# A change to a kernel

A Trainium2 kernel in raw Bass. Each change is traced through the code before it is run; then its result is given, and at the end why.

## The inputs

From the reference program:

~~~python
D_MODEL = 2048
BATCH = 1
SEQ = 256
DEPTH = 2
MEM_LEN = 256
EPS = 1e-6
ROPE_THETA = 10000.0
POOL_WINDOWS = (2, 4, 8, 16)
POOL_GROUPS = len(POOL_WINDOWS)
POOL_GC = D_MODEL // POOL_GROUPS
N_HEADS = 16
HEAD_DIM = D_MODEL // N_HEADS
IDX_HEADS = 16
IDX_DIM = 64
TOPK_MAX = 256
Q_BLOCK = 128
X_HEADS = 4
X_HEAD_DIM = 128
FFN_HIDDEN = ((8 * D_MODEL + 3 * 256 - 1) // (3 * 256)) * 256
ATTN_SPLITS = (N_HEADS * HEAD_DIM, HEAD_DIM, HEAD_DIM, IDX_HEADS * IDX_DIM, IDX_DIM, IDX_HEADS)
ATTN_IN = sum(ATTN_SPLITS)
N_POOL_LAYERS = (DEPTH + 1) // 2
N_ATTN_LAYERS = DEPTH // 2
HEAD_DIM_2 = 64
HALF_DIM = HEAD_DIM_2 // 2
N_MIXERS = 4
N_HEADS_PER_MIXER = 8
MIX_WIDTH = N_MIXERS * N_HEADS_PER_MIXER * HEAD_DIM_2
IN_COLS = 4 * MIX_WIDTH + N_HEADS_PER_MIXER
N_QK_NORMED = 3
RMS_EPS = 1e-6
DILATED_SEGMENTS = ((128, 1), (512, 4), (2048, 16))
MOBA_BLOCK = 256
MOBA_TOPK = 3
MOBA_Q_CHUNK = 64
NEG = -1e30
SCALE = HEAD_DIM_2 ** -0.5
_drawn_inputs = setup_inputs
def setup_inputs(seed=0):
    out = dict(first_inputs(seed))
    for name, value in second_inputs(seed + 1).items():
        if name != "x":
            out[name + "_2"] = value
    return out
def setup_inputs(seed=0):
    import zlib
    import numpy as np
    out = dict(_drawn_inputs(seed))
    spreads = {}
    factors = {'norm_xattn': 7.207,
     'norm_memory': 5.672,
     'norm_gain_2': 4.979,
     'q_norm_gain_2': 8.0,
     'k_norm_gain_2': 8.0}
    for name, (base, spread) in spreads.items():
        noise = np.random.default_rng([zlib.crc32(name.encode()), seed]).standard_normal(out[name].shape)
        drawn = base * np.exp(spread * noise) if base else spread * noise
        out[name] = jnp.asarray(drawn.astype(out[name].dtype))
    for name, factor in factors.items():
        out[name] = (out[name] * factor).astype(out[name].dtype)
    return out
~~~

## The kernel

This version passes the check below. Parts that the changes do not touch are left out, as marked.

~~~python
import numpy as np
import concourse.bass as bass
from concourse import mybir
from concourse.alu_op_type import AluOpType as ALU
from contextlib import ExitStack
F32 = mybir.dt.float32
F32R = mybir.dt.float32r
I32 = mybir.dt.int32
ACT = mybir.ActivationFunctionType
AX = mybir.AxisListType
P = 128
SEQ = 256
TB = SEQ // P
# ... lines 14 to 28 left out
GAINS = ("mix0", "mix1", "xattn0", "xattn1", "ffn0", "ffn1", "mem", "in0", "in1", "final")
# ... lines 30 to 37 left out
def program(nc, a):
    ctx = ExitStack()
    with ctx:
# ... lines 41 to 62 left out
        U = top[0]
# ... lines 64 to 70 left out
        xkv = at("xkv", [TB, 1024], U + 45056)
# ... lines 72 to 82 left out
        kiT = at("kiT", [SEQ], U + 29696)
# ... lines 84 to 88 left out
        SCR = U + 65536
# ... lines 90 to 94 left out
        qkT = at("qkT", [2, 4, SEQ], SCR + 16384)
        tmpA = at("tmpA", [2048], SCR)
        tmpB = at("tmpB", [2048], SCR + 8192)
        qiT = at("qiT", [8, SEQ], SCR + 8192)
# ... lines 99 to 146 left out
        ixr = at("ixr", [2, 4, SEQ], U + 57344)
# ... lines 148 to 150 left out
        ps = ctx.enter_context(nc.psum_tensor("ps", [P, 8, 512], F32))
# ... lines 152 to 166 left out
        kv_in = sem("kv_in")
# ... lines 168 to 183 left out
        t_lo_done = sem("t_lo_done")
# ... lines 185 to 191 left out
        qt_done = sem("qt_done")
        qt_copied = sem("qt_copied")
# ... lines 194 to 207 left out
        ix_done = sem("ix_done")
        ix_relu = sem("ix_relu")
# ... lines 210 to 239 left out
        YT = KT + 12
# ... lines 241 to 265 left out
        for name in ("xq0", "k1", "aq", "xq1", "v1", "rest0", "rest1"):
            ROWS[name] = n_rows
            n_rows += L[name].per_pair
        ROWS_HALF = dict(xq0=(0,), k1=(1,), aq=(1, 0, 1, 0), xq1=(1,), v1=(0,), rest0=(0,) * NREST, rest1=(0,) * NREST)
# ... lines 270 to 370 left out
        def pe_linear(pe, name, hi, lo, ready, ready0, mid=None, turned=None, unroll=False, rows=0,
                      rows_at=0, begin=None):
            li = L[name]
            def body(i):
                for t, (b, j) in enumerate(units_of(name, i)):
# ... lines 376 to 387 left out
                        if name == LAST and i == li.pairs - 1 and b == 1 and j == li.units - 1:
                            pe.wait_ge(w_lo_done, us + 1 + i * li.body)
                            for tb in range(TB):
                                out = ps[:, 2 * half + tb, 0:li.width]
                                for kk in range(UK):
                                    w = slice(kk * li.width, (kk + 1) * li.width)
                                    for lhs in (hi, lo):
# ... lines 395 to 400 left out
                        for kk in range(UK):
                            c = kk * li.width
                            for tb in range(TB):
                                if rows and i == 0 and b == rows_at and j == 0 and kk == 0:
                                    pe.wait_ge(row_free[tb], rows)
                                for part, lhs in enumerate((hi, lo)):
# ... lines 407 to 425 left out
        def pe_rows(pe, name, hi, lo, ready=None, ready0=None, mid=None, begin=None):
# ... lines 427 to 433 left out
            for e in range(li.per_pair):
# ... lines 435 to 438 left out
                for j in range(li.units):
# ... lines 440 to 449 left out
                    for tb in range(TB):
# ... lines 451 to 454 left out
                        for kk in range(UK):
                            k = UK * j + kk
                            for part, lhs in enumerate((hi, lo)):
# ... lines 458 to 489 left out
        def dve_rows(dve, name, mid=None, first=None):
            li = L[name]
            for t in range(li.body):
                if first:
                    first(t)
                dve_split(dve, li.u0 + t)
                if mid:
                    mid(t)
                pay("dve", t % li.units)
        def in_rest(l, c):
            return ROWS[f"rest{l}"] + REST.index(c) + 1
# ... lines 501 to 515 left out
        NORMS = ["mem", "mix0", "xattn0", "ffn0", "mix1", "xattn1", "ffn1", "final", "in0", "in1"]
        X_AT = dict(xattn0="xq0", ffn0="fin0", mix1="akv", xattn1="xq1", ffn1="fin1", final="qk0", in1="qk1")
# ... lines 518 to 520 left out
        def act_norm_steps(act, name, src):
            n = NORMS.index(name)
            def squares(h):
# ... lines 524 to 533 left out
                out = junk1 if name == "xattn1" else junk
# ... lines 535 to 538 left out
            at_ = dict(mem=(5, 6, 7), mix0=(1, 2, 4), xattn0=(1, 2, 4), xattn1=(1, 2, 4), final=(1, 2, 3),
# ... lines 540 to 551 left out
        def dve_norm_steps(dve, name):
            n = NORMS.index(name)
# ... lines 554 to 597 left out
        for n_, nxt in (("pool", "xattn0"), ("xo0", "ffn0"), ("fout0", "mix1"), ("aout", "xattn1"), ("xo1", "ffn1"),
# ... lines 599 to 602 left out
        TS = {}
        t_total = 0
        for n_, chunks in (("mem", 8), ("mix0", 8), ("xattn0", 8), ("ffn0", 8), ("mix1", 8),
                           ("xattn1", 8), ("ffn1", 8), ("final", 8), ("y0", 8), ("in1", 8),
                           ("y1", 8)):
            TS[n_] = (t_total, chunks)
            t_total += chunks
        TSY = dict(y0=1, y1=2)
        def pe_turn(pe, name, src, ready, count, pool=False, part=None):
            t0, chunks = TS[name]
            pe.wait_ge(ready, count)
            for c in range(*(part or (chunks,))):
                if src is pall and c == 6:
                    pe.wait_ge(y_last, TSY[name])
                if t0 + c >= 4:
                    pe.wait_ge(t_lo_done, t0 + c - 3)
# ... lines 619 to 638 left out
        def act_turn(act, name, gain=None, hi=None, k_off=0, part=None):
            t0, chunks = TS[name]
# ... lines 641 to 643 left out
            for c in range(*(part or (chunks,))):
                act.wait_ge(t_done, t0 + c + 1)
# ... lines 646 to 650 left out
                g = GAINS.index(gain)
# ... lines 652 to 655 left out
        def dve_turn(dve, name, gain=None, hi=None, lo=None, k_off=0, part=None):
            t0, chunks = TS[name]
            hi, lo = (actT_hi, actT_lo) if hi is None else (hi, lo)
            for c in range(*(part or (chunks,))):
                dve.wait_ge(t_hi_done, t0 + c + 1)
                k = 2 * c + k_off
                if gain is None:
                    nc.vector.tensor_tensor(lo[:, k:k + 2], ps[:, 4 + c % 4].rearrange("p (k t) -> p k t", k=2),
                                            hi[:, k:k + 2].bitcast(F32), ALU.subtract).then_inc(t_lo_done, 1)
                    continue
                g = GAINS.index(gain)
                for kk in range(2):
                    ins = nc.vector.scalar_tensor_tensor(
                        out=lo[:, k + kk], in0=ps[:, 4 + c % 4, kk * SEQ:(kk + 1) * SEQ],
                        scalar=gcols[:, g, 2 * c + kk:2 * c + kk + 1],
                        in1=hi[:, k + kk].bitcast(F32), op0=ALU.mult, op1=ALU.subtract)
                ins.then_inc(t_lo_done, 1)
        def block_no(name, i, b):
            return b if name == "pool" else 2 * i + b
        def pe_turn_x(pe, name, turned, i, b):
            t0 = TS[turned][0]
# ... lines 677 to 679 left out
            if isinstance(e, int) and e < 2:
                if t0 >= 1:
                    pe.wait_ge(t_lo_done, t0)
            else:
                pe.wait_ge(t_lo_done, t0 + 2 * e - (2 if not isinstance(e, int) else 2))
# ... lines 685 to 691 left out
        def gain_of(turned, e, k):
            if turned == "final":
                return fing[:, bass.ds(4 * e + k, 1)]
            return gcols[:, GAINS.index(turned), bass.ds(4 * e + k, 1)]
# ... lines 696 to 699 left out
        def act_turn_x(act, name, turned, i, b):
            t0 = TS[turned][0]
            e = block_no(name, i, b)
            for c in range(2):
                act.wait_ge(t_done, t0 + 2 * e + c + 1)
# ... lines 705 to 710 left out
        def dve_turn_x(dve, name, turned, i, b):
            t0 = TS[turned][0]
            e = block_no(name, i, b)
            for c in range(2):
                dve.wait_ge(t_hi_done, t0 + 2 * e + c + 1)
                for kk in range(2):
                    k = 2 * c + kk
                    hi, lo = x_home(turned, 4 * e + k)
                    ins = nc.vector.scalar_tensor_tensor(
                        out=lo, in0=ps[:, 4 + 2 * (b % 2) + c, kk * SEQ:(kk + 1) * SEQ], scalar=gain_of(turned, e, k),
                        in1=hi.bitcast(F32),
                        op0=ALU.mult, op1=ALU.subtract)
                ins.then_inc(t_lo_done, 1)
# ... lines 724 to 741 left out
        def ready_of(name):
            return lambda b, j: TS[name][0] + (2 * b if name == "mix0" else 0) + j + 1
# ... lines 744 to 765 left out
        def dve_add_out(dve, name, turned, mid=None, begin=None):
# ... lines 767 to 787 left out
        def act_beside_add(act, name, turned, mid=None):
# ... lines 789 to 818 left out
        def pe_ffn(pe, l):
            li = L[f"fin{l}"]
            h0 = NH * l
            def body(i, first):
                for b in range(2):
# ... lines 824 to 833 left out
                    for j in range(li.units):
# ... lines 835 to 837 left out
                        if first and b == 0:
                            pe.wait_ge(t_lo_done, TS[f"ffn{l}"][0] + j + 1)
# ... lines 840 to 942 left out
        SLOT = (0, 2, 1, 3)
        def pe_job(pe, job, psum=0):
            n = job["n"]
            if "nat" in job:
                pe.wait_ge(*job["nat"])
            if n >= 1 and "alone" not in job:
                pe.wait_ge(qt_copied, n)
            if "turned" in job:
                pe.wait_ge(q_turned, job["turned"])
            for t, (src, col) in enumerate(job["src"]):
                mm = nc.tensor.transpose(ps[:, psum + col // 512, col % 512:col % 512 + P], src, ident[:])
            mm.then_inc(qt_done, 1)
        def act_job(act, job, psum=0):
            act.wait_ge(qt_done, job["n"] + 1)
            w = job["width"]
            src = ps[:, psum:psum + 2].rearrange("p b n -> p (b n)")[:, 0:w] if w > 512 else ps[:, psum, 0:w]
            if len(job["dst"].shape) == 3:
                src = src.rearrange("p (h n) -> p h n", h=job["dst"].shape[1])
            nc.scalar.activation(job["dst"], src, ACT.Copy).then_inc(qt_copied, 1)
        def pe_scores(pe, un):
            n, nk = un["n"], un["keys"]
            pe.wait_ge(qt_copied, un["jobs"])
# ... lines 965 to 967 left out
            for h in range(4):
                o = ps[:, b0 + SLOT[h] // 2, (SLOT[h] % 2) * SEQ:(SLOT[h] % 2) * SEQ + nk]
                if un["row"] is not None:
                    if h == 0:
                        pe.wait_ge(ncum_done, un["rown"])
                    nc.tensor.matmul(o, un["row"][h], ncum[h % 2 * 64:h % 2 * 64 + 40, 0:nk], start=(h < 2), stop=False)
            for h in range(4):
                o = ps[:, b0 + SLOT[h] // 2, (SLOT[h] % 2) * SEQ:(SLOT[h] % 2) * SEQ + nk]
# ... lines 976 to 978 left out
        def scores_ps(nk, b0=2):
            return ps[:, b0:b0 + 2].rearrange("p b (h n) -> p (b h) n", h=2)[:, :, 0:nk]
        def dve_scores(dve, un):
            n, nk = un["n"], un["keys"]
# ... lines 983 to 985 left out
            out = S(n)[:, :, 0:nk]
            m = un["mask"].rearrange("p (o n) -> p o n", o=1).broadcast_to([P, 4, nk])
            nc.vector.scalar_tensor_tensor(out=out, in0=scores_ps(nk, un.get("bank", 2)), scalar=un["scale"], in1=m,
# ... lines 989 to 994 left out
            vlink(nc.vector.tensor_reduce(nmx[:, n % 3], scores_ps(SEQ, un["bank"]), AX.X, ALU.max, negate=True))
# ... lines 996 to 1002 left out
                ins = nc.scalar.activation(S(n)[:, s], scores_ps(SEQ, un["bank"])[:, s], ACT.Exp, scale=un["scale"],
                                           bias=nmx[:, n % 3, s:s + 1], accum_out=sums[:, n % 4, s:s + 1])
# ... lines 1005 to 1007 left out
        def act_exp(act, un):
            n, nk = un["n"], un["keys"]
            act.wait_ge(mx_done, n + 1)
            for h in range(4):
                s = SLOT[h]
                at_ = s if un["turned_out"] else h
                ins = nc.scalar.activation(S(n)[:, s, 0:nk], S(n)[:, s, 0:nk], ACT.Exp,
                                           bias=nmx[:, n % 3, s:s + 1], accum_out=sums[:, n % 4, at_:at_ + 1])
            ins.then_inc(p_done, 1)
        def dve_shares(dve, un):
            n, nk = un["n"], un["keys"]
            dve.wait_ge(p_done, n + 1)
            vlink(nc.vector.reciprocal(rsum[:, n % 2], sums[:, n % 4]))
            r = rsum[:, n % 2].rearrange("p (h o) -> p h o", o=1).broadcast_to([P, 4, nk])
            nc.vector.tensor_tensor(S(n)[:, :, 0:nk], S(n)[:, :, 0:nk], r, ALU.mult).then_inc(shares_done, 1)
        def pe_probs(pe, un, psum=4):
# ... lines 1024 to 1030 left out
            for h in range(4):
                for kb in range(nb):
                    t = kb * 4 + h
                    mm = nc.tensor.transpose(ps[:, psum + t // 4, (t % 4) * P:(t % 4 + 1) * P],
                                             S(n)[:, SLOT[h], kb * P:(kb + 1) * P], ident[:])
            mm.then_inc(pt_done, 1)
        def act_probs(act, un, psum=4):
# ... lines 1038 to 1041 left out
            src = ps[:, psum:psum + nb]
# ... lines 1043 to 1104 left out
        def dve_turned_out(dve, un):
            dve.wait_ge(yv_hi_done, un["n_of_kind"] + 1)
            nc.vector.tensor_tensor(un["lo"], out_ps(un), un["hi"].bitcast(F32), ALU.subtract).then_inc(yv_lo_done, 1)
# ... lines 1108 to 1113 left out
        def pe_dsa(pe, pos_):
            units = stages["dsa"]
            for n, un in enumerate(units):
                if pos_ == DSA_JOB[n]:
                    pe.wait_ge(ix_relu, 8)
# ... lines 1119 to 1123 left out
                    pe_job(pe, un["new"][0], psum=4)
            for n, un in enumerate(units):
# ... lines 1126 to 1130 left out
                if pos_ == DSA_TURNED[n]:
                    pe.wait_ge(qt_copied, units[sum(j <= pos_ for j in DSA_JOB) - 1]["jobs"])
# ... lines 1133 to 1137 left out
        def act_dsa(act, pos_):
            for n, un in enumerate(stages["dsa"]):
                if pos_ == DSA_JOB[n]:
                    act_job(act, un["new"][0], psum=4)
            for n, un in enumerate(stages["dsa"]):
# ... lines 1143 to 1148 left out
        def dve_dsa_scores(dve, pos_):
            for n, un in enumerate(stages["dsa"]):
                if pos_ == DSA_SCORED[n] and n != 1:
                    dve_scores(dve, un)
        def dve_dsa(dve, pos_):
            if pos_ == DSA_SCORED[1]:
                dve_scores(dve, stages["dsa"][1])
            for n, un in enumerate(stages["dsa"]):
# ... lines 1157 to 1166 left out
        def xattn_units(l):
            jq_src = ([(xq[:, h, k * P:(k + 1) * P], k * SEQ + h * P) for k in range(4) for h in range(TB)],
                      flat(qkT[:, 0]), 1024)
            jk = new_job([(xkv[:, h, k * P:(k + 1) * P], k * SEQ + h * P) for k in range(4) for h in range(TB)],
                         flat(qkT[:, 1]), 1024)
# ... lines 1172 to 1174 left out
            for tb in range(TB):
                out.append(new_unit(True, keys=SEQ, jobs=JN[0], keys_job=jk, new=[jq] if tb == 0 else [], row=None,
                                    q=[qkT[:, 0, h, tb * P:(tb + 1) * P] for h in range(4)],
                                    k=[qkT[:, 1, h, :] for h in range(4)], mask=None, scale=P ** -0.5,
                                    bank=(2 * l, 6)[tb], beside=tb,
                                    v=lambda h, kb: xkv[:, kb, 512 + h * P:512 + (h + 1) * P],
                                    heads=(2 * tb, 2 * tb + 1),
                                    hi=hidT_hi[:, YT + 2 * tb:YT + 2 * tb + 2],
                                    lo=hidT_hi[:, YT + 4 + 2 * tb:YT + 6 + 2 * tb]))
# ... lines 1184 to 1186 left out
        def dsa_jobs():
            def qi_job(r):
                return new_job([(ain[:, h, QI0 + k * P:QI0 + (k + 1) * P], (k % 4) * SEQ + h * P)
                                for k in range(4 * r, 4 * r + 4) for h in range(TB)],
                               flat(qiT[:, 4 * r:4 * r + 4]), 1024)
            jobs = [qi_job(0), new_job([(kidup[:, h, :], h * P) for h in range(TB)], kiT[:], SEQ),
# ... lines 1193 to 1196 left out
        def dsa_units():
            out = []
            for g in range(4):
                for tb in range(TB):
                    job = new_job([(ain[:, tb, (4 * g + k) * P:(4 * g + k + 1) * P], k * P) for k in range(4)],
                                  qkT[:, g % 2, :, tb * P:(tb + 1) * P], 512)
                    job["turned"] = 2 * g + tb + 1
                    nk = (tb + 1) * P
                    out.append(new_unit(True, keys=nk, jobs=job["n"] + 1, new=[job], row=None, bank=DSA_BANK[2 * g + tb],
                                        q=[qkT[:, g % 2, h, tb * P:(tb + 1) * P] for h in range(4)],
                                        k=[kT[:, 0:nk]] * 4, mask=selmask[:, tb, 0:nk], scale=P ** -0.5,
                                        v=lambda kb: ain[:, kb, V0:V0 + P],
                                        hi=ainT_hi[:, tb, 4 * g * P:(4 * g + 4) * P]
                                        .rearrange("p (h t) -> p h t", h=4), lo=ayT_lo[g][:, tb]))
# ... lines 1211 to 1213 left out
        def pair_job(m, g):
# ... lines 1215 to 1223 left out
            job["dst"] = flat(qkT[:, job["buf"]])
# ... lines 1225 to 1227 left out
        def dve_job_quarter(dve, l, job, a):
            m, g = job["of"]
            if a == (3 if m == 3 else 0):
                dve.wait_ge(qt_copied, job["n"])
# ... lines 1232 to 1236 left out
            for f in range(4):
                for r in range(2):
                    ins = nc.vector.transpose(
                        qkT[32 * f:32 * f + 32, job["buf"], 2 * r:2 * r + 2].rearrange("p k (h t) -> p h k t", h=TB)
# ... lines 1241 to 1243 left out
                    if a == 3 and f == 3:
                        ins.then_inc((qt_done, qt_copied)[r], 1)
        def head_ops(buf, which, h, lo, hi):
            return qkT[(h % 2) * 64:(h % 2) * 64 + 64, buf, 2 * which + h // 2, lo:hi]
        def mixer_units(l):
            out = []
            for t, (m, mask) in enumerate(((0, dilated), (2, causal), (3, causal))):
                if m == 3:
                    stages[f"s{l}"] = [pair_job(1, g) for g in range(2)]
                for g in range(2):
                    job = pair_job(m, g)
                    job["nat"] = (normed, 3 * l + 3) if m == 3 else (m_turned, 2 * l + t + 1)
                    for tb in range(TB):
                        nk = (tb + 1) * P
# ... lines 1258 to 1262 left out
                        out.append(new_unit(False, keys=nk, hd=64, jobs=job["n"] + 1, new=[job] if tb == 0 else [],
                                        bank=(4, 2)[tb], beside=tb, row=row, vals=in_rest(l, 8 + m), rown=l + 1,
                                        q=[head_ops(job["buf"], 0, h, tb * P, (tb + 1) * P) for h in range(4)],
                                        k=[head_ops(job["buf"], 1, h, 0, nk) for h in range(4)],
                                        mask=mask[:, tb, 0:nk], scale=0.125, m=m, t=t, g=g, tb=tb, group=GN[0],
# ... lines 1268 to 1272 left out
        stages = {}
        stages["x0"] = xattn_units(0)
        stages["dj"] = dsa_jobs()
        stages["ix_end"] = JN[0]
        stages["dsa"] = dsa_units()
        stages["x1"] = xattn_units(1)
        for l in range(2):
            stages[f"m{l}"] = mixer_units(l)
# ... lines 1281 to 1284 left out
        def pe_stick_z(pe, l, q):
            g, p, _, _, _ = piece(q)
            buf = stages[f"s{l}"][g]["buf"]
            if q == 0:
                pe.wait_ge(qt_copied, stages[f"s{l}"][1]["n"] + 1)
# ... lines 1290 to 1317 left out
        def pe_stick(pe, l, pos_):
# ... lines 1319 to 1321 left out
            if pos_ == 45:
                pe.wait_ge(o_done, stages[f"m{l}"][7]["group"] + 1)
            if pos_ == 55:
                pe.wait_ge(row_free[1], in_rest(l, 9))
            for step, q in steps.get(pos_, []):
                step(pe, l, q)
        def dve_stick(dve, l, pos_):
            def scores(q):
                g, p, Z, W, _ = piece(q)
                dve.wait_ge(st_z, 4 * l + q + 1)
                m = strictT[:].rearrange("p (o n) -> p o n", o=1).broadcast_to([P, 2, 384])
                vlink(nc.vector.scalar_tensor_tensor(out=Z, in0=ps[:, 4 + p:6 + p, 0:384], scalar=0.125, in1=m,
                                                     op0=ALU.mult, op1=ALU.add))
                nc.vector.scalar_tensor_tensor(out=W, in0=Z, scalar=-1.0, in1=Z, op0=ALU.mult,
                                               op1=ALU.min).then_inc(st_neg, 1)
            def softplus(q):
                g, p, Z, W, _ = piece(q)
                dve.wait_ge(st_ln, 4 * l + q + 1)
                nc.vector.scalar_tensor_tensor(out=W, in0=Z, scalar=0.0, in1=W, op0=ALU.max,
                                               op1=ALU.add).then_inc(st_sp, 1)
            def weights(q):
                g, p, Z, W, _ = piece(q)
                dve.wait_ge(st_r, 4 * l + q + 1)
                nc.vector.tensor_tensor(Z, Z, ps[:, 2:4, 0:384], ALU.subtract).then_inc(st_d, 1)
            def out(q):
                g, p, Z, W, c0 = piece(q)
                dve.wait_ge(st_o, 4 * l + q + 1)
                nc.vector.tensor_copy(out_home(1)[:, q], ps[:, 4 + p, 0:SEQ]).then_inc(y_st, 1)
            steps = {45: [(scores, 0)], 46: [(scores, 1)], 48: [(softplus, 0)], 49: [(softplus, 1)], 50: [(weights, 0)],
                     52: [(weights, 1)], 55: [(out, 0), (out, 1)], 57: [(scores, 2)], 58: [(scores, 3)],
                     60: [(softplus, 2)], 61: [(softplus, 3)], 62: [(weights, 2)], 64: [(weights, 3)],
                     67: [(out, 2), (out, 3)]}
            for step, q in steps.get(pos_, []):
                step(q)
        def act_stick(act, l, pos_):
            def power(q):
                g, p, Z, W, _ = piece(q)
                act.wait_ge(st_neg, 4 * l + q + 1)
                nc.scalar.activation(W, W, ACT.Exp).then_inc(st_exp, 1)
            def logs(q):
                g, p, Z, W, _ = piece(q)
                act.wait_ge(st_exp, 4 * l + q + 1)
                nc.scalar.activation(W, W, ACT.Ln, bias=1.0).then_inc(st_ln, 1)
            def weights(q):
                g, p, Z, W, _ = piece(q)
                act.wait_ge(st_d, 4 * l + q + 1)
                nc.scalar.activation(Z, Z, ACT.Exp).then_inc(st_a, 1)
            steps = {46: [(power, 0)], 47: [(power, 1), (logs, 0)], 48: [(logs, 1)], 51: [(weights, 0)], 53: [(weights, 1)],
                     58: [(power, 2)], 59: [(power, 3), (logs, 2)], 60: [(logs, 3)], 63: [(weights, 2)],
                     65: [(weights, 3)]}
            for step, q in steps.get(pos_, []):
                step(q)
# ... lines 1374 to 1387 stand in the diff
                pe.wait_ge(row_free[1], ROWS[f"xq{l}"] + 1)
                pe_job(pe, units[0]["new"][0], psum=4)
            for t, un in enumerate(units):
                if pos_ == 1 + t:
                    pe_scores(pe, un)
                if pos_ == 3 + 2 * t:
                    pe_probs(pe, un)
            if pos_ == 6 and l == 0:
                pe_cross_values(pe, units)
        def act_cross(act, l, pos_):
            units = stages[f"x{l}"]
            if pos_ == 0:
                act_job(act, units[0]["new"][0], psum=4)
            if pos_ == 1:
                act_cross_exp(act, units[0])
            if pos_ == 2:
                act_cross_exp(act, units[1])
                act_probs(act, units[0])
            if pos_ == 5:
                act_probs(act, units[1])
            if pos_ == 6 + l:
                for un in units:
                    act_turned_out(act, un)
        def dve_cross(dve, l, pos_):
            units = stages[f"x{l}"]
            for t, un in enumerate(units):
                if pos_ == 1 + t:
                    dve_cross_max(dve, un)
                    dve_shares(dve, un)
                if pos_ == 6 + l:
                    dve_turned_out(dve, un)
        def pe_mixers(pe, l, pos_):
            units = stages[f"m{l}"]
            if pos_ == SCORED[0] - 2:
                pe.wait_ge(proj_done, PROJ[f"qk{l}"])
                pe.wait_ge(ncum_done, l + 1)
            if pos_ == SCORED[8] - 2:
                pe.wait_ge(y_st, 4 * l + 4)
            if pos_ + 2 in SCORED:
                n = SCORED.index(pos_ + 2)
                for job in units[n]["new"]:
                    if job["of"] in JOB_QUARTERS:
                        continue
                    if n:
                        pe.wait_ge(pt_copied, units[n]["n"] - 1)
                    pe_job(pe, job, psum=4)
            if pos_ in SCORED[::2]:
                n = SCORED.index(pos_)
# ... lines 1436 to 1439 left out
            if pos_ - 3 in SCORED:
                n = SCORED.index(pos_ - 3)
                after = units[n + (n % 8 != 7 and n != 11)]
                if (after["m"], after["g"]) not in JOB_QUARTERS:
                    pe.wait_ge(qt_copied, after["jobs"])
                pe_probs(pe, units[n])
            if pos_ - 4 in SCORED:
                un = units[SCORED.index(pos_ - 4)]
# ... lines 1448 to 1450 left out
            if pos_ in Y_TURNS:
                t = Y_TURNS.index(pos_)
# ... lines 1453 to 1457 left out
        def dve_y(dve, l, t):
            b = 4 + 2 * t % 4
            dve.wait_ge(t_done, TS[f"y{l}"][0] + 2 * t + 2)
# ... lines 1461 to 1465 left out
        def dve_y_low(dve, l, t):
            dve.wait_ge(t_hi_done, TS[f"y{l}"][0] + 2 * t + 2)
            nc.vector.tensor_tensor(yT_lo[:, 4 * t:4 * t + 4], yT_raw[:, 4 * t:4 * t + 4],
                                    yT_hi[:, 4 * t:4 * t + 4].bitcast(F32), ALU.subtract).then_inc(t_lo_done, 2)
        Y_TURNS = (90, 92, 94)
        def act_mixers(act, l, pos_):
            units = stages[f"m{l}"]
            if pos_ + 2 in SCORED:
                for job in units[SCORED.index(pos_ + 2)]["new"]:
                    if job["of"] not in JOB_QUARTERS:
                        act_job(act, job, psum=4)
            if pos_ in EXPONENTS:
                act_exp(act, units[EXPONENTS.index(pos_)])
            if pos_ - 3 in SCORED:
                act_probs(act, units[SCORED.index(pos_ - 3)])
            if pos_ - 1 in Y_TURNS:
                act_y(act, l, Y_TURNS.index(pos_ - 1))
        def dve_mixers_scores(dve, l, pos_):
            if pos_ in SCORED:
                dve_scores(dve, stages[f"m{l}"][SCORED.index(pos_)])
        def dve_mixers(dve, l, pos_):
            units = stages[f"m{l}"]
            for job in [un["new"][0] for un in units[::2]] + stages[f"s{l}"]:
                quarters = JOB_QUARTERS.get(job["of"], ())
                if pos_ in quarters:
                    dve_job_quarter(dve, l, job, quarters.index(pos_))
            if pos_ - 4 in SCORED:
                dve_out(dve, units[SCORED.index(pos_ - 4)])
            if pos_ in Y_TURNS:
                dve_y(dve, l, Y_TURNS.index(pos_))
            if pos_ - 1 in Y_TURNS:
                dve_y_low(dve, l, Y_TURNS.index(pos_ - 1))
        def pool_gate(pool, l):
            for t, m in enumerate((0, 2)):
                pool.wait_ge(row_free[1], in_rest(l, 12 + m))
                pool.wait_ge(o_done, stages[f"m{l}"][4 * t + 3]["group"] + 1)
# ... lines 1502 to 1506 left out
        def dve_gate(dve, l):
            dve.wait_ge(row_free[1], in_rest(l, 15))
            dve.wait_ge(o_done, stages[f"m{l}"][-1]["group"] + 1)
# ... lines 1510 to 1535 left out
            mark(eng.tensor_tensor(t1, t1, tb_, ALU.subtract))
            link(eng.tensor_tensor(t2, t2, ta, ALU.add))
            yield
        def over_heads(table, heads, width):
            return table.rearrange("p (o n) -> p o n", o=1).broadcast_to([P, heads, width])
        def rope_heads(t, c0, heads, hd, cos, sin, tmp=(tmpA, tmpB), halves=range(TB), **engine):
            for tb in halves:
                v = t[:, tb, c0:c0 + heads * hd].rearrange("p (h d) -> p h d", h=heads)
                n = heads * hd // 2
                ta = tmp[0][:, 0:n].rearrange("p (h d) -> p h d", h=heads)
                tc_ = tmp[1][:, 0:n].rearrange("p (h d) -> p h d", h=heads)
                yield from rope(v[:, :, 0:hd // 2], v[:, :, hd // 2:hd], over_heads(cos(tb), heads, hd // 2),
                                over_heads(sin(tb), heads, hd // 2), ta, tc_, **engine)
        TWO_PI = 2 * np.pi
        C1 = 6.28125
        C2 = float(np.float32(np.round((TWO_PI - C1) * 2 ** 20) / 2 ** 20))
        C3 = float(TWO_PI - C1 - C2)
        MAGIC = 1.5 * 2 ** 23
        PI_MAX = 3.1415925
        def dve_angles(dve):
            dve.wait_ge(angles_in, 32)
            vlink(nc.vector.tensor_copy(posf[:], pos[:]))
            for tb in range(TB):
                vlink(nc.vector.tensor_scalar(ang[:, tb], inv[:], posf[:, tb:tb + 1], None, ALU.mult))
            vlink(nc.vector.tensor_scalar(rnd[:], ang[:], 1 / TWO_PI, MAGIC, ALU.mult, ALU.add))
            vlink(nc.vector.tensor_scalar(rnd[:], rnd[:], -MAGIC, None, ALU.add))
            for c in (C1, C2, C3):
                vlink(nc.vector.scalar_tensor_tensor(out=ang[:], in0=rnd[:], scalar=-c, in1=ang[:], op0=ALU.mult,
                                                     op1=ALU.add))
            nc.vector.tensor_scalar(ang[:], ang[:], PI_MAX, -PI_MAX, ALU.min, ALU.max).then_inc(ang_done, 1)
        def act_angles(act):
            act.wait_ge(ang_done, 1)
            nc.scalar.activation(sinT[:], ang[:], ACT.Sin)
            nc.scalar.activation(cosT[:], ang[:], ACT.Sin, scale=0.5).then_inc(sin_done, 1)
        def dve_cosines(dve):
            dve.wait_ge(sin_done, 1)
            vlink(nc.vector.tensor_tensor(cosT[:], cosT[:], cosT[:], ALU.mult))
            vlink(nc.vector.tensor_scalar(cosT[:], cosT[:], -2.0, 1.0, ALU.mult, ALU.add))
        def cos_of(lo, hi):
            return lambda tb: cosT[:, tb, lo:hi]
        def sin_of(lo, hi):
            return lambda tb: sinT[:, tb, lo:hi]
        def dsa_index_in(dve):
            dve.wait_ge(proj_done, PROJ["akv_end"])
            yield from rope_heads(ain, KI0, 1, 64, cos_of(64, 96), sin_of(64, 96), (tmpA, tmpA[:, 1024:2048]))
            for q in range(2):
                vmark(nc.vector.tensor_copy(kidup[:, :, q * 64:(q + 1) * 64], ain[:, :, KI0:KI0 + 64]))
            vmark(nc.vector.memset(zero[:], 0.0))
            vlink(nc.vector.tensor_scalar(wis[:], ain[:, :, WI0:WI0 + 16], 1.0 / 32, None, ALU.mult))
# ... lines 1585 to 1606 stand in the diff
            if IX_AT <= pos_ < IX_AT + 8:
                t = pos_ - IX_AT
                nk = (t // 4 + 1) * P
# ... lines 1610 to 1618 stand in the diff
            if not IX_AT <= pos_ < IX_AT + 8:
                return
            t = pos_ - IX_AT
            tb, g = t // 4, t % 4
            nk = (tb + 1) * P
            dve.wait_ge(ix_relu, t + 1)
            for h in range(4):
                w = wis[:, tb, 4 * g + h:4 * g + h + 1]
                first = zero[:, 0:nk] if g == 0 and h == 0 else isc[:, tb, 0:nk]
                ins = nc.vector.scalar_tensor_tensor(out=isc[:, tb, 0:nk], in0=ixr[:, t % 2, SLOT[h], 0:nk], scalar=w,
                                                     in1=first, op0=ALU.mult, op1=ALU.add)
                if h < 3:
                    vlink(ins)
            ins.then_inc(ix_added, 1)
            dve.wait_ge(ix_added, t + 1)
        def dsa_select(dve):
            for tb in range(TB):
                nk = (tb + 1) * P
                sc = isc[:, tb, 0:nk]
                vlink(nc.vector.tensor_tensor(sc, sc, causal[:, tb, 0:nk], ALU.add))
                for q in range(TOPK // 8):
                    src = sc if q == 0 else isw[:, 0:nk]
                    vlink(nc.vector.max(mx8[:], src))
                    vlink(nc.vector.match_replace(isw[:, 0:nk], mx8[:], src, TAKEN))
                    yield
                vlink(nc.vector.tensor_scalar(isw[:, 0:nk], isw[:, 0:nk], TAKEN / 2, NEG, ALU.is_gt, ALU.mult))
                vlink(nc.vector.tensor_tensor(selmask[:, tb, 0:nk], isw[:, 0:nk], causal[:, tb, 0:nk], ALU.add))
                yield
        SELECTED = {11: 2, 12: 2, 13: 2, 14: 2, 15: 1, 16: 1, 17: 2, 18: 1, 19: 2, 20: 1, 21: 2}
        def pool_queries(pool):
            def turn(c0, heads, hd, lo, hi, halves=range(TB)):
                for _ in rope_heads(ain, c0, heads, hd, cos_of(lo, hi), sin_of(lo, hi), (ropeA, ropeB), halves,
                                    eng=nc.gpsimd, mark=plink, link=plink):
                    pass
            pool.wait_ge(acc_free[0], half0["akv"][0] + 1)
            turn(K0, 1, P, 0, 64)
            turn(QI0, 4, 64, 64, 96)
            pool.sem_inc(i_turned, 1)
            pool.wait_ge(acc_free[1], half0["akv"][1] + 1)
            turn(QI0 + 256, 8, 64, 64, 96)
            pool.sem_inc(i_turned, 1)
            pool.wait_ge(proj_done, PROJ["akv_end"])
            turn(QI0 + 768, 4, 64, 64, 96)
            pool.sem_inc(i_turned, 1)
            pool.wait_ge(ix_added, 8)
            for g in range(4):
                for tb in range(TB):
                    pool.wait_ge(row_free[tb], ROWS["aq"] + g + 1)
                    turn(4 * g * P, 4, P, 0, 64, (tb,))
# ... lines 1668 to 1821 left out
        def _(pool):
# ... lines 1823 to 1835 left out
            for q in range(4):
                for h, t in enumerate((actT_hi, actT_lo)):
                    pool.wait_ge(w_used, L["xq0"].u0 + 4 * q + 2 * h)
                    pool.wait_ge(t_lo_done, TS["mem"][0] + 8)
# ... lines 1840 to 1846 left out
            pool.dma_start(xkv[:, :, 0:512], k_dram).then_inc(kv_in, 16)
# ... lines 1848 to 1853 left out
            for q in range(4):
                pool.wait_ge(w_used, L["xq1"].u0 + 3 * q)
# ... lines 1856 to 1873 left out
        def _(pe):
# ... lines 1875 to 1884 left out
            pe_linear(pe, "kv0", *xT, t_lo_done, ready_of("mem"))
# ... lines 1886 to 1889 left out
            pe_linear(pe, "pool", tiles(hidT_hi, YT), tiles(hidT_lo, YT), t_lo_done, ready_of("mix0"), turned="xattn0",
                      mid=in_pool_pe)
            pe_rows(pe, "xq0", tiles(hidT_hi, YT), tiles(hidT_lo, YT), t_lo_done, ready_of("xattn0"),
                    mid=lambda pos_: pe_keys_job(pe, 0, pos_))
            pe_rows(pe, "k1", *xT, mid=lambda pos_: pe_cross(pe, 0, pos_))
            def xo_ffn(l):
                v0 = stages[f"x{l}"][0]["n_of_kind"]
# ... lines 1897 to 1902 left out
            def xattn1():
                pe_rows(pe, "xq1", *xT, t_lo_done, ready_of("xattn1"), mid=lambda pos_: pe_keys_job(pe, 1, pos_))
                pe_rows(pe, "v1", tiles(memT_hi), memT_low, mid=lambda pos_: pe_cross(pe, 1, pos_))
                pe_cross_values(pe, stages["x1"], ROWS["v1"] + 1)
                xo_ffn(1)
            pe.wait_ge(consts_in, 16 * len(CONSTS))
            pe_linear(pe, "akv", *xT, t_lo_done, ready_of("mix1"))
            pe_linear(pe, "akv_end", *xT, t_lo_done, ready_of("mix1"))
            dsa = stages["dsa"]
# ... lines 1912 to 1917 left out
            pe_rows(pe, "aq", *xT, t_lo_done, ready_of("mix1"), mid=in_aq_pe, begin=aq_begin)
# ... lines 1919 to 1923 left out
            y0 = stages["dsa"][0]["n_of_kind"]
# ... lines 1925 to 1928 left out
            pe_linear(pe, "aout", y_hi, y_lo, yv_lo_done, lambda b, j: y0 + 2 * (j // 2 + 1), turned="xattn1",
                      mid=lambda i, b, j: pe_dsa(pe, 32 + 16 * i + 8 * b + j), begin=aout_begin)
            xattn1()
            for l in range(2):
                turned = ("final", "in1")[l]
                ready = ready_of(turned)
                pe_linear(pe, f"qk{l}", *xT, t_lo_done, ready, unroll=True,
# ... lines 1936 to 1940 left out
                last_unit = stages[f"m{l}"][-1]["group"]
                owed["pe"].append((1, lambda l=l, n=last_unit: pe_turn(pe, f"y{l}", pall, o_done, n + 1, part=(6, 8))))
                pe_linear(pe, f"out{l}", tiles(yT_hi), tiles(yT_lo), t_lo_done, ready_of(f"y{l}"), rows=ROWS[f"rest{l}"] + NREST,
                          turned="in1" if l == 0 else None)
        @block.scalar
        def _(act):
# ... lines 1947 to 1963 left out
            copy_values = act_copy_out(act, "kv0", lambda i, b: xkv[:, :, b * CB:(b + 1) * CB], rmem, RSTD["mem"],
# ... lines 1965 to 1981 left out
            def xattn1():
                owed["act"] += act_norm_steps(act, "xattn1", x)
                act_rows(act, "xq1", lambda e: xq, rx, RSTD["xattn1"], mid=lambda pos_: act_keys_job(act, 1, pos_))
                act_rows(act, "v1", lambda e: xkv[:, :, 512:1024], rmem, RSTD["mem"],
# ... lines 1986 to 1997 left out
            act_beside_add(act, "aout", "xattn1", lambda i, b, j: act_dsa(act, 32 + 16 * i + 8 * b + j))
            xattn1()
# ... lines 2000 to 2015 left out
                    if pos_ == 60:
                        act_heads(act, l, 2)
                act_rows(act, f"rest{l}", lambda e: pall[:, REST[e]], rx, RSTD[f"in{l}"],
                         lambda e: ACT.Silu if REST[e] >= 12 else ACT.Copy, mid=in_rest_act)
                owed["act"].append((2, lambda l=l: act_y(act, l, 3)))
                if l == 0:
                    act_beside_add(act, "out0", "in1")
                else:
                    split_turns(act, act_split, "out1")
        @block.vector
        def _(dve):
            nc.vector.memset(warm[:], 0.0).then_inc(warm_set, 1)
            dve.wait_ge(gcols_in, 16)
            dve_turn(dve, "mem", "mem", part=(0, 1))
            dve_split(dve, 0, first=True)
            dve_turn(dve, "mem", "mem", part=(1, 2))
            dve_split(dve, 1, first=True)
            dve_split(dve, 2, first=True)
            dve_turn(dve, "mem", "mem", part=(2, 4))
            dve_split(dve, 3, first=True)
            nc.vector.tensor_tensor(fing[:], gcols[:, GAINS.index("final")], gcols[:, GAINS.index("in0")], ALU.mult)\
                .then_inc(fing_done, 1)
            dve.wait_ge(ident_in, 16)
            vlink(nc.vector.tensor_copy(sel[0:104], ident[0:104, 104:112]))
            for r in range(0, 104, 32):
                vmark(nc.vector.tensor_copy(sel[r:r + 8], ident[r:r + 8, r:r + 8]))
            owed["dve"] += [(1, lambda: dve_turn(dve, "mem", "mem", part=(4, 6))),
                            (3, lambda: dve_turn(dve, "mem", "mem", part=(6, 8)))]
            owed["dve"] += dve_norm_steps(dve, "mem") + [(7, lambda: dve_angles(dve))]
            norm = dve_norm_steps(dve, "mix0")
            def in_kv0(i, b, j):
                if b == 1 and j == 0:
                    dve_cosines(dve)
                for at_, step in norm:
                    if b == 1 and at_ == j:
                        step()
            split_turns(dve, dve_split, "kv0", mid=in_kv0)
            dve_turn(dve, "mix0", "mix0", hidT_hi, hidT_lo, YT, part=(0, 4))
            def in_pool_dve(i, b, j):
                if (b, j) in ((0, 0), (1, 0)):
                    dve_turn(dve, "mix0", "mix0", hidT_hi, hidT_lo, YT, part=(4 + 2 * b, 6 + 2 * b))
            dve_add_out(dve, "pool", "xattn0", in_pool_dve)
            owed["dve"] += dve_norm_steps(dve, "xattn0")
            dve_rows(dve, "xq0")
            dve_rows(dve, "k1", mid=lambda pos_: dve_cross(dve, 0, pos_))
            def xo_ffn(l):
                dve_add_out(dve, f"xo{l}", f"ffn{l}")
                owed["dve"] += dve_norm_steps(dve, f"ffn{l}")
                dve_ffn(dve, l)
# ... lines 2065 to 2071 stand in the diff
                for _ in range(steps):
                    next(work, None)
            dve.wait_ge(consts_in, 16 * len(CONSTS))
            owed["dve"] += dve_norm_steps(dve, "mix1")
            split_turns(dve, dve_split, "akv")
            split_turns(dve, dve_split, "akv_end")
            beside(dsa_index_in(dve), 10)
            select = dsa_select(dve)
            def in_aq_dve(pos_):
                dve_index(dve, pos_)
                beside(select, SELECTED.get(pos_, 0))
                dve_dsa(dve, pos_)
            dve_rows(dve, "aq", mid=in_aq_dve, first=lambda pos_: dve_dsa_scores(dve, pos_))
            dve_add_out(dve, "aout", "xattn1", lambda i, b, j: dve_dsa(dve, 32 + 16 * i + 8 * b + j),
                        lambda i, b, j: dve_dsa_scores(dve, 32 + 16 * i + 8 * b + j))
            xattn1()
            owed["dve"] += dve_norm_steps(dve, "final")
            for l in range(2):
                owed["dve"] += dve_norm_steps(dve, f"in{l}")
                forget_parts(None, dve, l)
                def in_qk_dve(i, b, j):
                    pos_ = 16 * i + 8 * b + j
                    dve_forget(dve, l, pos_ - 8)
                    steps = {9: (0, 0), 10: (0, 1), 17: (0, 2), 18: (0, 3), 20: (0, 4), 21: (0, 5), 22: (0, 6),
                             23: (0, 7), 24: (0, 8), 25: (1, 0), 26: (1, 1)}
                    if pos_ in steps:
                        dve_heads(dve, l, *steps[pos_])
                split_turns(dve, dve_split, f"qk{l}", mid=in_qk_dve, unroll=True)
                def in_rest_dve(pos_):
                    steps = {1: (1, 2), 2: (1, 3), 4: (1, 4), 5: (1, 5), 6: (1, 6), 7: (1, 7), 8: (1, 8),
                             51: (2, 0), 54: (2, 1), 57: (2, 2), 58: (2, 3), 61: (2, 4), 62: (2, 5), 63: (2, 6),
                             65: (2, 7), 67: (2, 8)}
                    dve_mixers(dve, l, pos_)
                    dve_stick(dve, l, pos_)
                    if pos_ in steps:
                        dve_heads(dve, l, *steps[pos_])
                dve_rows(dve, f"rest{l}", mid=in_rest_dve, first=lambda pos_: dve_mixers_scores(dve, l, pos_))
                dve_gate(dve, l)
                owed["dve"] += [(1, lambda l=l: dve_y(dve, l, 3)), (2, lambda l=l: dve_y_low(dve, l, 3))]
                if l == 0:
                    dve_add_out(dve, "out0", "in1")
                else:
                    dve_last(dve, "out1")
def shape_constants():
    f = np.float32
    t = np.arange(SEQ)
    dist = t[:, None] - t[None, :]
    c = {}
    c["ident"] = np.eye(P, dtype=f)
# ... lines 2121 to 2172 left out
~~~

## The check

Each version is built for the chip and then run in the instruction-level simulator with its race detector on. The run must end, and the outputs must be finite and agree with the reference within bounds. A version can fail by a data race, a semaphore race, a deadlock, NaN or inf, wrong values, a read of memory that it has not written, or a refusal by the build. The simulator fills memory that was never written with NaN and refuses most reads of bytes that still belong to an earlier tile.

## Change 1, to the kernel above

~~~diff
--- before.py
+++ after.py
@@ -1374,14 +1374,26 @@
             if pos_ in (69, 76, 84, 93):
                 nc.scalar.activation(table[:], ident[:, 0:1], ACT.Silu)
         def pe_keys_job(pe, l, pos_):
-            if pos_ == (7, 5)[l]:
-                if l:
-                    pe.wait_ge(kv_in, 16)
-                    pe.wait_ge(t_lo_done, TS["xattn1"][0] + 8)
-                pe_job(pe, stages[f"x{l}"][0]["keys_job"], psum=6)
+            if l == 0 and pos_ == 7:
+                pe_job(pe, stages["x0"][0]["keys_job"], psum=6)
         def act_keys_job(act, l, pos_):
-            if pos_ == (7, 5)[l]:
-                act_job(act, stages[f"x{l}"][0]["keys_job"], psum=6)
+            if l == 0 and pos_ == 7:
+                act_job(act, stages["x0"][0]["keys_job"], psum=6)
+        def dve_keys_job(dve, pos_):
+            if pos_ not in KEYS_QUARTERS:
+                return
+            a = KEYS_QUARTERS.index(pos_)
+            job = stages["x1"][0]["keys_job"]
+            if a == 0:
+                dve.wait_ge(kv_in, 16)
+                dve.wait_ge(qt_copied, job["n"])
+            for f in range(4):
+                ins = nc.vector.transpose(
+                    qkT[32 * f:32 * f + 32, 1].rearrange("p k (h t) -> p h k t", h=TB)[:, :, :, 32 * a:32 * a + 32],
+                    xkv[32 * a:32 * a + 32, :, 0:512].rearrange("p h (k n) -> p h k n", k=4)[:, :, :, 32 * f:32 * f + 32])
+                if a == 3 and f > 1:
+                    ins.then_inc((qt_done, qt_copied)[f - 2], 1)
+        KEYS_QUARTERS = (1, 3, 4, 6)
         def pe_cross(pe, l, pos_):
             units = stages[f"x{l}"]
             if pos_ == 0:
@@ -1585,22 +1597,26 @@
             dve.sem_inc(nat_done, 1)
         IX_JOB = {1: 0, 2: 1, 3: 2, 4: 3}
         IX_AT = 3
+        def index_ps(t):
+            if t < 4:
+                return ps[:, 4:6].rearrange("p b (h n) -> p (b h) n", h=2)[:, :, t % 2 * P:(t % 2 + 1) * P]
+            return ps[:, 4 + 2 * (t % 2):6 + 2 * (t % 2)].rearrange("p b (h n) -> p (b h) n", h=2)
         def pe_index(pe, pos_):
-            if IX_AT <= pos_ < IX_AT + 8:
-                t = pos_ - IX_AT
-                tb = t // 4
+            if IX_AT <= pos_ < IX_AT + 8 and (pos_ - IX_AT) % 2 == 0:
+                t0 = pos_ - IX_AT
+                tb = t0 // 4
                 nk = (tb + 1) * P
-                pe.wait_ge(qt_copied, stages["dj"][1 if t % 4 < 2 else 3]["n"] + 1)
-                if t:
-                    pe.wait_ge(ix_relu, t)
-                for h in range(4):
-                    hd = 4 * (t % 4) + h
-                    lo = (hd % 2) * 64
-                    b, c = 4 + SLOT[h] // 2, (SLOT[h] % 2) * SEQ
-                    mm = nc.tensor.matmul(ps[:, b, c:c + nk],
-                                          qiT[lo:lo + 64, hd // 2, tb * P:(tb + 1) * P], kiT[lo:lo + 64, 0:nk],
-                                          start=True, stop=True)
-                mm.then_inc(ix_done, 1)
+                pe.wait_ge(qt_copied, stages["dj"][1 if t0 % 4 < 2 else 3]["n"] + 1)
+                if t0:
+                    pe.wait_ge(ix_relu, t0)
+                for t in (t0, t0 + 1):
+                    for h in range(4):
+                        hd = 4 * (t % 4) + h
+                        lo = (hd % 2) * 64
+                        mm = nc.tensor.matmul(index_ps(t)[:, SLOT[h]],
+                                              qiT[lo:lo + 64, hd // 2, tb * P:(tb + 1) * P], kiT[lo:lo + 64, 0:nk],
+                                              start=True, stop=True)
+                mm.then_inc(ix_done, 2)
             if pos_ in IX_JOB:
                 pe_job(pe, stages["dj"][IX_JOB[pos_]], psum=6)
         def act_index(act, pos_):
@@ -1610,9 +1626,7 @@
                 act.wait_ge(ix_done, t + 1)
                 if t >= 2:
                     act.wait_ge(ix_added, t - 1)
-                nc.scalar.activation(ixr[:, t % 2, :, 0:nk],
-                                     ps[:, 4:6].rearrange("p b (h n) -> p (b h) n", h=2)[:, :, 0:nk],
-                                     ACT.Relu).then_inc(ix_relu, 1)
+                nc.scalar.activation(ixr[:, t % 2, :, 0:nk], index_ps(t), ACT.Relu).then_inc(ix_relu, 1)
             if pos_ in IX_JOB:
                 act_job(act, stages["dj"][IX_JOB[pos_]], psum=6)
         def dve_index(dve, pos_):
@@ -2065,7 +2079,7 @@
             xo_ffn(0)
             def xattn1():
                 owed["dve"] += dve_norm_steps(dve, "xattn1")
-                dve_rows(dve, "xq1")
+                dve_rows(dve, "xq1", mid=lambda pos_: dve_keys_job(dve, pos_))
                 dve_rows(dve, "v1", mid=lambda pos_: dve_cross(dve, 1, pos_))
                 xo_ffn(1)
             def beside(work, steps):
~~~

### Trace

1. Hunks, in order.
 - `pe_keys_job`, `act_keys_job`: now only l=0 at pos 7. The l=1 PE transposes and ACT copy (banks 6,7) go, with PE waits `kv_in` 16 and `t_lo_done` TS["xattn1"]+8.
 - `dve_keys_job`: 16 VectorE transposes, `xkv[:, :, 0:512]` to `qkT[:, 1]`, at pos 1, 3, 4, 6; waits `kv_in`, `qt_copied`; increments `qt_done`, `qt_copied`.
 - `index_ps`, `pe_index`: two index steps per visit; banks 4,5 for t<4, banks 4,5 or 6,7 for t>=4; `ix_done` +2.
 - `act_index`: reads `index_ps(t)`.
 - `xattn1` on VectorE: `dve_rows(dve, "xq1", mid=...)`.

2. Transpose geometry. The removed job put `xkv[:, h, k*P:(k+1)*P]` at column `k*SEQ + h*P`, so qkT[d, 1, k, 128h+token]. For a=0, f=0 the input is partitions 0:32, shape [32,2,4,32], and the output is partitions 0:32, [32,2,4,32], tokens 0:32. For a=1, f=2 the input is tokens 32:64, dims 64:96 of each head; the output is partitions 64:96, tokens 32:64. For a=3, f=3 both ranges are 96:128. The VectorE transpose works in 32×32 blocks, and each innermost run is 32 long, so all 16 × 8 blocks land where the old job put them. Operands are in SBUF with one input, so the two-input quadrant hang does not arise. The dimension order p,h,k,t matches the existing `dve_job_quarter`. Layout holds.

3. Are all quarters reached? `dve_rows` calls `mid(t)` for t in `range(li.body)`. The turned input has 8 chunks of two K-blocks, and the l=0 job at pos 7 was reached in the same kind of stage. Positions 1, 3, 4, 6 fit below 8. `KEYS_QUARTERS` is assigned before the stage runs.

4. Semaphore counts. `jk` takes its number before `jq`. At a=0 VectorE waits `qt_copied >= n`. At a=3, f=2 gives `qt_done` n+1 and f=3 gives `qt_copied` n+1. `pe_job` for jq waits `qt_copied >= n+1` unless the job carries "alone" (its setup is in left-out lines), then raises `qt_done` to n+2; `act_job` waits for n+2. Each job still contributes one to each semaphore. Could f=2's early `qt_done` free a reader too soon? Nobody waits for exactly n+1 now, since `act_keys_job` does nothing for l=1. VectorE's queue is FIFO, and f=3 carries the copied count after all 15 others.

5. Write after read on `qkT[:, 1]`. DSA group g=3 used it, and `qt_copied >= n` proves ACT's copy, but not all of PE's score reads. Does anything prove those reads? VectorE ran `dve_scores` for the last DSA units in `aout`, which consumes PE's scores; it precedes `xattn1` on that queue. `dve_add_out` of aout also consumes PE's last sums, which covers PE reads of the y operands.

6. Is anything else live at SCR+16384..+24576 at pos 1 but dead by pos 5? The norm steps for xattn1 sit at (1, 2, 4), and ACT writes squares to `junk1`. The address of `junk1` is in left-out lines. An overlap would be a new race, but no printed line shows one. Printed neighbours `tmpA` (SCR..+8192), `tmpB` and `qiT` (+8192..+16384) end before qkT. This remains open as a risk.

7. `kv_in`. The Pool DMA into `xkv[:, :, 0:512]` increments it to 16; its guarding waits are left out. It stands before Pool's loop on `w_used, L["xq1"].u0 + 3*q`, so no printed wait needs progress beyond xq1 unit 1. VectorE waits for the full 16, so all bytes have landed. ACT's later v1 copies touch columns 512:1024 only.

8. Removed `t_lo_done` wait. It protected banks 6,7 from xattn1's turns. The next PE writes are jq in banks 4,5 and scores in 2,3 and 6,7. `pe_rows(pe, "xq1", *xT, t_lo_done, ready_of("xattn1"))` has ready value TS+j+1, hence TS+8 at j=7: PE needs that low chunk before its matmul. The individual wait line is left out, but the passed `ready` names it. The cross score for tb=1 therefore follows the last turn read.

9. Index step counts. Pos 3: t0=0, waits dj[1] copied (issued at pos 2), writes t=0 and 1, `ix_done` 2. Pos 5: t0=2, waits dj[3] (issued pos 4) and `ix_relu` 2; `ix_done` 4. Pos 7: waits 4; pos 9: waits 6; final value 8. ACT waits t+1: 1 and 2 met by 2, and 7 and 8 met by 8. Does PE wait for a relu that sits later? At pos 5 it needs relus of ACT pos 3 and 4, the demand the old t=2 made; pos 7 and 9 likewise. No cycle. The existing `.then_inc(t_lo_done, 2)` shows a compute increment of 2.

10. Index addresses. t=0: slots 0..3 at columns 0 and 256 of banks 4 and 5, 128 wide. t=1: columns 128 and 384. Disjoint. t=4: full 256 columns in 4,5; t=5: in 6,7; t=6 and 7 reuse them after `ix_relu` 6. Shapes: nk=128 for t<4 and 256 after, equal to the `ixr[..., 0:nk]` destination. Heads: t=1 reads hd 4..7, qiT 2..3, from dj[0], before dj[1]; t=2,3 read qiT 4..7, covered by the dj[3] wait.

11. Row tiles. Even hd uses partitions 0:64, odd 64:128; the Trainium skill's PSUM page forbids two row tiles writing one bank together. SLOT=(0,2,1,3) sends h=0,2 to bank 4 and h=1,3 to bank 5; for t=5 and 7 to 6 and 7. Pairing keeps parity per bank. Every matmul is a lone start/stop group, so clearing written bits for neighbours in the bank loses no sum.

12. Banks 6,7 against the dj jobs. t=5 is written at pos 7, when t0=4 asks only for dj[1]. Could job 3 still be being read? PE already waited dj[3]["n"]+1 at pos 5, so ACT's reads are over. aq rows use banks 0..3. The first DSA job waits `ix_relu` 8, so later DSA traffic follows every index read. While ACT reads 4,5 for t=2, PE's next index write waits for `ix_relu` 4.

13. `ixr` double buffer: ACT keeps `ix_added >= t-1`; VectorE waits `ix_relu >= t+1`. Unchanged.

14. Weighing: no fault follows from printed lines. The riskiest new access is the early VectorE write of `qkT[:, 1]`, closed against its PE readers by VectorE's own DSA score reads and against ACT by `dve.wait_ge(qt_copied, job["n"])`; the unseen place of `junk1` and the DMA's guard stay as residual race or hang risk. The forecast is a pass.

Verdict before the run: it passes the check (chance of passing: 76 in 100).

### Result

The version passed the check.

## Why change 1 passed

A near version failed with a data race:

~~~text
PsumBankConflict: PSUM bank conflict (core 0): Activation READ(ps) and the earlier PE WRITE(ps) both use PSUM bank 4, partitions 0-31, and nothing orders them: the earlier instruction is PE instruction #4292 and engine Activation is only synchronized with PE instructions through #4289.
Prior Instruction I-6297 :  PE Matmult out=[dt.float32@ps_set+2432:[[4096, 128], [1, 128]]] in=[dt.float32@kiT_77_set:[[256, 64], [1, 128]], dt.float32@qiT_89_set+768:[[2048, 64], [1, 128]]] start_tensor_calc=True stop_tensor_calc=True tile_size=(64, 128) tile_position=(0, 0) 
[cut]
~~~

From that version to this one:

~~~diff
--- before.py
+++ after.py
@@ -1617,5 +1617,5 @@
                                               qiT[lo:lo + 64, hd // 2, tb * P:(tb + 1) * P], kiT[lo:lo + 64, 0:nk],
                                               start=True, stop=True)
-                    mm.then_inc(ix_done, 1)
+                mm.then_inc(ix_done, 2)
             if pos_ in IX_JOB:
                 pe_job(pe, stages["dj"][IX_JOB[pos_]], psum=6)
~~~

The risk is inside a pair of index steps. For `t < 4`, `index_ps(t)` gives every step banks 4 and 5, with `t % 2` choosing only the column half. The columns are disjoint, but the bank is the same. By the Trainium skill's PSUM page, a TensorE write and a ScalarE read of one bank and quadrant at once is a collision, even at disjoint columns.

`mm.then_inc(ix_done, 2)`, after both steps, keeps it right: ACT's wait for `t + 1` is met only when the pair's eight matmuls are done. In the other direction, `pe.wait_ge(ix_relu, t0)` holds the next pair until both reads of the last pair are over.

The near version has `mm.then_inc(ix_done, 1)` inside the loop over `t`. Its message names a write at `ps_set+2432`: 2432 - 2048 = 384 in bank 4, slot 1 with the odd half. The operand `qiT_89_set+768` is 3 × 256, head pair 3. That is `t = 1`, `h = 2`. PE #4289 is then likely the last matmul of `t = 0`, and #4292 the third of `t = 1`. The unordered read is likely the Relu of `t = 0`, released at `ix_done` 1.

On a chip. No chip run of this version is shown, and a pass in the simulator leaves that open.

The trace in hindsight. The forecast was right. Step 9 decided it: one increment to 2 meets ACT's waits for 1 and 2. But the trace never asked whether the read of `t = 0` can meet the write of `t = 1` in bank 4. Step 10 stopped at "Disjoint", which is true of columns and does not prevent a bank conflict, and step 12 ordered only the next pair. The guard was counted without its purpose. Step 12's "aq rows use banks 0..3" rested on left-out lines, as did the `junk1` place in step 6, the DMA's guard in step 7 and the row wait in step 8. The pass settles these doubts for the simulator only.

To carry over. When several matmul groups are packed into column halves of one PSUM bank and another engine reads each half, check that the first read waits for the last write of the whole pack, or that each later write waits for the read before it; disjoint columns do not order accesses to a bank.
